# A change to a kernel

A Trainium2 kernel in raw Bass. Each change is traced through the code before it is run; then its result is given, and at the end why.

## The inputs

From the reference program:

~~~python
D_MODEL = 1024
BATCH = 1
SEQ = 2048
DEPTH = 1
MIX_W = 256
N_BRANCH = 4
CONV_A = 3
SC_HEADS = 4
POOL_WINDOWS = (2, 4, 8, 16)
POOL_GROUPS = len(POOL_WINDOWS)
POOL_GC = MIX_W // POOL_GROUPS
S5_GROUP_CH = 16
S5_GROUPS = MIX_W // S5_GROUP_CH
S5_STATE = 64
S5_EIG_CLIP = -1e-4
LRU_HEADS = 4
LRU_HD = MIX_W // LRU_HEADS
LRU_CONV = 4
LRU_C = 8.0
COLS_A = 3 * MIX_W
COLS_B = MIX_W
COLS_C = MIX_W
COLS_D = 2 * MIX_W
IN_COLS = COLS_A + COLS_B + COLS_C + COLS_D
N_GROUPS = 4
EXP_PER_GROUP = 8
N_EXPERTS = N_GROUPS * EXP_PER_GROUP
TOP_K = 2
D_EXPERT = 512
MOE_BLOCK = 128
EPS = 1e-6
kernel_name = "hybrid_gated_conv_pool_s5_rglru_hmoe"
~~~

The reference program's inputs, by name, type and shape:

~~~text
x: float32 [1, 2048, 1024]
norm1_g: float32 [1, 1024]
w_in: float32 [1, 1024, 1792]
conv_a_w: float32 [1, 3, 256]
pool_w: float32 [1, 4, 64, 64]
pool_b: float32 [1, 4, 64]
pool_scale: float32 [1, 256]
s5_lambda_re: float32 [1, 16, 64]
s5_lambda_im: float32 [1, 16, 64]
s5_log_step: float32 [1, 16]
s5_b_re: float32 [1, 16, 64, 16]
s5_b_im: float32 [1, 16, 64, 16]
s5_c_re: float32 [1, 16, 16, 64]
s5_c_im: float32 [1, 16, 16, 64]
s5_d: float32 [1, 256]
s5_glu_w: float32 [1, 256, 256]
s5_glu_b: float32 [1, 256]
lru_conv_w: float32 [1, 4, 256]
lru_conv_b: float32 [1, 256]
lru_wa: float32 [1, 4, 64, 64]
lru_ba: float32 [1, 4, 64]
lru_wx: float32 [1, 4, 64, 64]
lru_bx: float32 [1, 4, 64]
lru_lambda: float32 [1, 256]
merge_gate_w: float32 [1, 1024, 4096]
merge_gate_b: float32 [1, 4096]
branch_w: float32 [1, 4, 256, 1024]
w_out: float32 [1, 1024, 1024]
norm2_g: float32 [1, 1024]
router_group_w: float32 [1, 1024, 4]
router_group_b: float32 [1, 4]
router_expert_w: float32 [1, 1024, 32]
router_expert_b: float32 [1, 32]
expert_w1: float32 [1, 32, 1024, 512]
expert_w3: float32 [1, 32, 1024, 512]
expert_w2: float32 [1, 32, 512, 1024]
final_norm_g: float32 [1024]
~~~

## The kernel

This version passes the check below. Parts that the changes do not touch are left out, as marked.

~~~python
import math
from contextlib import ExitStack
import concourse.bass as bass
from concourse import mybir
F32 = mybir.dt.float32
F32R = mybir.dt.float32r
I32 = mybir.dt.int32
U32 = mybir.dt.uint32
ALU = mybir.AluOpType
ACT = mybir.ActivationFunctionType
AX = mybir.AxisListType
ds = bass.ds
P = 128
T = 2048
D = 1024
KD = D // P
TT = T // P
W = 256
NF = 14
NBR = 4
G, EPG = 4, 8
E = G * EPG
DE = 512
# ... lines 24 to 31 stand in the diff
GELU_C = 0.044715
GELU_S = math.sqrt(2.0 / math.pi)
MAGIC = 12582912.0
class Ring:
    def __init__(self, full, free, banks, uses):
        self.full, self.free, self.banks, self.uses = full, free, banks, list(uses)
        assert len(self.uses) % len(banks) == 0
        self.per = len(self.uses)
    def bank(self, use):
        return self.banks[self.uses.index(use) % len(self.banks)]
    def turn(self, use):
        return self.uses.index(use) + 1
class Steps:
    def __init__(self, eng, sem, per=0):
        self.eng, self.sem, self.per, self.n, self.base = eng, sem, per, 0, 0
    def trip(self, base):
        self.base, self.n = base, 0
    def mark(self, inst):
        inst.then_inc(self.sem, 1)
        self.n += 1
# ... lines 52 to 76 left out
def mix_branches(nc, io, dram, held_sems):
    CT = 512
# ... lines 79 to 85 left out
    with ExitStack() as ctx:
        def sb(name, shape, dt=F32):
            return ctx.enter_context(nc.sbuf_tensor(name, shape, dt))
        def sem(name):
            held_sems.append(nc.alloc_semaphore(name))
            return held_sems[-1]
# ... lines 92 to 94 left out
        for n, f in enumerate(SLOT_F):
# ... lines 96 to 133 left out
        xT = sb("xT", [P, KD, CT])
# ... lines 135 to 167 left out
        y_full, y_free, y_pre, y_sq, y_u, y_t, yg_full, glu_t = (sem("y_full"), sem("y_free"), sem("y_pre"), sem("y_sq"),
                                                               sem("y_poly"), sem("y_tanh"), sem("y_gelu"), sem("glu_tanh"))
        ys_full, ys_out = sem("ys_full"), [sem(f"ys_out{i}") for i in range(NBR)]
        passed = sem("mix_passed")
        block = ctx.enter_context(nc.Block())
        GPER, BPER = gr.per, br.per
        def held(eng, value):
            return value if isinstance(value, int) else eng.snap(value)
# ... lines 176 to 178 left out
        halves = [slice(64 * q, 64 * q + 64) for q in range(2)]
# ... lines 180 to 184 left out
        for q, rows in enumerate(halves):
# ... lines 186 to 198 left out
        def rotation_tables(eng, steps, s0, s1):
            k = 1
            n = s1 - s0
            while k < CT:
# ... lines 203 to 208 left out
                steps.link(eng.tensor_tensor(tcos[:, s0:s1, k:2 * k], t1, t2, ALU.subtract))
# ... lines 210 to 214 left out
        def _(sp):
# ... lines 216 to 219 left out
            def load_x(first):
                for t in range(TC):
                    sp.dma_start(xin[:, t], io["x"][0, ds(first + t * P, P), :]).then_inc(x_in[t], 16)
            def store_xT(first):
                sp.dma_start(dram["xT"][:, :, ds(first, CT)].rearrange("k p t -> p k t"), xT[:]).then_inc(xT_out, 16)
# ... lines 225 to 236 left out
            for i, nm in enumerate(("pool_w", "lru_wa", "lru_wx")):
# ... lines 238 to 246 left out
            for i, f in enumerate(FIRST_F):
                sp.wait_ge(gr.full, first_turn(0, f))
                load_win(i + NW)
            def trip(c, last):
# ... lines 251 to 262 left out
                if not last:
# ... lines 264 to 267 left out
                    for i, f in enumerate(FIRST_F):
                        sp.wait_ge(gr.full, gb + (first_turn(1, f) - PRE))
                        load_win(i + NW)
                for i, b in enumerate((1, 3, 0, 2)):
                    sp.wait_ge(ys_full, c8 + 2 * i + 2)
                    sp.sem_inc(passed, 1)
                    sp.dma_start(dram["ys"][b, :, :, ds(c * CT, CT)].rearrange("j p t -> p j t"), ys[:, b]).then_inc(ys_out[b], 16)
# ... lines 275 to 283 left out
        def _(pool):
# ... lines 285 to 293 left out
            with pool.Fori(0, CH) as c:
                for s in range(NS):
                    pool.wait_ge(rot_in, c * NS + s + 1)
                    pool.tensor_tensor(m[:, 0], m[:, 0], m[:, 1], ALU.add).then_inc(scan_d, 1)
                    pool.tensor_tensor(m[:, 2], m[:, 2], m[:, 3], ALU.subtract).then_inc(scan_d, 1)
# ... lines 299 to 301 left out
                    pool.tensor_tensor(hst[:, s % 2, 0], m[:, 4], m[:, 5], ALU.subtract).then_inc(pstep, 1)
                    pool.tensor_tensor(hst[:, s % 2, 1], m[:, 6], m[:, 7], ALU.add).then_inc(pstep, 1)
                    pool.wait_ge(pstep, c * 2 * NS + 2 * s + 2)
                    pool.sem_inc(passed, 1)
# ... lines 306 to 308 left out
        def _(act):
# ... lines 310 to 315 left out
            def scale_rows(c):
                act.wait_ge(rst_set, c + 1)
                for t in range(TC):
                    act.activation(xin[:, t], xin[:, t], ACT.Copy, scale=rst[:, t:t + 1]).then_inc(xh_full, 1)
            def copy_xT(c, base):
                act.wait_ge(xT_out, c * 16 + 16)
                for k in range(KD):
                    act.wait_ge(gr.full, base + k + 1)
                    act.activation(xT[:, k], gr.bank(("t", k))[:], ACT.Copy, scale=g1[:, k:k + 1]).then_inc(gr.free, 1)
            def evac_first(c):
                for f in FIRST_F:
                    act.wait_ge(gr.full, first_turn(c, f))
                    act.activation(DST[f], gr.bank(("f", f))[:], ACT.Copy).then_inc(gr.free, 1)
# ... lines 329 to 338 left out
            for i in range(2):
                for u in range(2):
                    act.activation(BT[i][:, u], ps[4 + i][:, u * P:(u + 1) * P], ACT.Copy).then_inc(pre_a, 1)
                    act.activation(CTr[i][:, u], ps[6 + i][:, u * P:(u + 1) * P], ACT.Copy,
                                   scale=(1.0 if i == 0 else -1.0)).then_inc(pre_a, 1)
            def trip(c, last):
                gb, c8 = held(act, c * GPER + PRE), held(act, c * 8)
                def evac(dst, f):
                    act.wait_ge(gr.full, gb + gr.turn(("f", f)))
                    act.activation(dst, gr.bank(("f", f))[:], ACT.Copy).then_inc(gr.free, 1)
                for n, f in enumerate(SLOT_F):
                    if f in (4, 5):
                        continue
                    if f in (12, 13):
                        act.wait_ge(gr.full, gb + gr.turn(("f", f)))
                        act.activation(lq[:, f - 12], gr.bank(("f", f))[:], ACT.Square).then_inc(lru_a, 1)
                    evac(DST[f], f)
                    if n == 3:
                        for j in range(2):
                            for i, nm in enumerate(("r", "i")):
                                act.wait_ge(gr.full, gb + gr.turn((nm, j)))
                                act.activation(lru[:, j, i], gr.bank((nm, j))[:], ACT.Tanh, scale=0.5,
                                               bias=vec[:, BA + i, j:j + 1]).then_inc(gr.free, 1)
                            act.wait_ge(gr.free, gb + gr.turn(("i", j)) + 2)
                            act.activation(lru[:, j, 2], lru[:, j, 0], ACT.Exp, scale=m4sp[:, j:j + 1],
                                           bias=m4sp[:, j:j + 1]).then_inc(astep, 1)
                            act.wait_ge(astep, c * 2 + j + 1)
                            act.activation(lru[:, j, 0], lru[:, j, 0], ACT.Tanh, scale=m4sp[:, j:j + 1],
                                           bias=m4sp[:, j:j + 1]).then_inc(lru_a, 1)
                            act.activation(lru[:, j, 3], lru[:, j, 2], ACT.Square).then_inc(lru_a, 1)
                    if n == 5:
                        for j in range(2):
                            act.wait_ge(gl_u, c * 2 + j + 1)
                            act.activation(lq[:, j], lq[:, j], ACT.Tanh, scale=GELU_S).then_inc(gl_t, 1)
                    if n == 7:
                        for j in range(2):
                            act.wait_ge(lru_q, c * 2 + j + 1)
                            act.activation(lru[:, j, 3], lru[:, j, 3], ACT.Sqrt, scale=-0.25).then_inc(lru_m, 1)
# ... lines 377 to 385 left out
                for j in range(2):
                    act.wait_ge(y_u, c * 2 + j + 1)
                    act.activation(yq[:, j], yq[:, j], ACT.Tanh, scale=GELU_S).then_inc(y_t, 1)
# ... lines 389 to 391 left out
                for j in range(2):
                    act.wait_ge(gr.full, gb + gr.turn(("glu", j)) - early)
                    act.activation(yq[:, j], gr.bank(("glu", j))[:], ACT.Tanh, scale=0.25,
# ... lines 395 to 402 left out
        def _(pe):
            def project(c, f, turn, ring):
# ... lines 405 to 407 left out
                for k in range(KD):
                    last = pe.matmul(ring.bank(("f", f))[:], win[:, i % NW, k], xT[:, k, :],
                                     start=(k == 0), stop=(k == KD - 1))
                last.then_inc(ring.full, 1)
            def turn_x(c, base):
                pe.wait_ge(xh_full, c * TC + TC)
                for k in range(KD):
                    pe.wait_ge(gr.free, base + k + 1)
                    for t in range(TC):
                        last = pe.transpose(gr.bank(("t", k))[:, t * P:(t + 1) * P], xin[:, t, k * P:(k + 1) * P], ident[:])
                    last.then_inc(gr.full, 1)
# ... lines 419 to 434 left out
            def trip(c, last_trip):
                gb, bb, sb_ = held(pe, c * GPER + PRE), held(pe, c * BPER), held(pe, c * NS)
                pe.wait_ge(gr.free, first_turn(c, 9) + 2)
                for n, f in enumerate(SLOT_F):
# ... lines 439 to 447 left out
                    if n == 3:
                        for j in range(2):
                            pe.wait_ge(xc_full, c * 2 + j + 1)
                            for i, nm in enumerate(("r", "i")):
                                pe.wait_ge(gr.free, gb + gr.turn((nm, j)))
                                pe.matmul(gr.bank((nm, j))[:], bd[:, 1 + i, j], xc[:, j], start=True, stop=True).then_inc(gr.full, 1)
                    if n == 7:
                        for j in range(2):
                            pe.wait_ge(pooled, c * 2 + j + 1)
                            pe.wait_ge(br.free, bb + br.turn(("pool", j)))
                            pe.matmul(br.bank(("pool", j))[:], bd[:, 0, j], ys[:, 1, j], start=True, stop=True).then_inc(br.full, 1)
                    if 2 <= n < NS + 2:
                        s = n - 2
                        u, q = s // 4, 32 * (s % 4)
                        if s % 4 == 0:
                            pe.wait_ge(y_free, c * 2 + u + 1)
# ... lines 464 to 481 left out
        def _(dve):
# ... lines 483 to 486 left out
            dve.sem_inc(y_free, 1)
# ... lines 488 to 598 left out
            dve.sem_inc(passed, 1)
            s = Steps(dve, dstep, DVE_STEPS)
            def trip(c, last):
# ... lines 602 to 655 left out
                def pool_mix():
# ... lines 657 to 659 left out
                    for j in range(2):
# ... lines 661 to 674 left out
                        dve.scalar_tensor_tensor(ys[:, 1, j], b[:, H:N], invw[:, j:j + 1], u[:, H:N], ALU.mult, ALU.subtract).then_inc(pooled, 1)
# ... lines 676 to 684 left out
                def conv_a(j):
                    stood(2 + j)
                    dve.wait_ge(br.full, bb + br.turn(("f", 4 + j)))
                    dve.tensor_tensor(va[:, j, 2:2 + CT], br.bank(("f", 4 + j))[:], bgcg[:, 2 + j], ALU.mult).then_inc(br.free, 1)
# ... lines 689 to 698 left out
                def y_in(u):
                    dve.wait_ge(y_full, cs + 4 * u + 4)
                    dve.scalar_tensor_tensor(yg[:, u], su[:, u], vec[:, SD, u:u + 1], yps[:], ALU.mult, ALU.add).then_inc(y_free, 1)
                    dve.wait_ge(y_free, c2 + u + 2)
# ... lines 703 to 746 left out
def merge_branches(nc, io, dram, logits, done_sems):
    TM = 512
# ... lines 749 to 755 left out
    PIECE = 4
    PIECES = (KD + 2 * NBR) // PIECE
    SU = NBR
    assert PIECES == MT == 4
    with ExitStack() as ctx:
        def sb(name, shape, dt=F32):
            return ctx.enter_context(nc.sbuf_tensor(name, shape, dt))
        def sem(name):
            return ctx.enter_context(nc.semaphore(name))
# ... lines 765 to 794 left out
        half_b, dstep, passed = sem("half_bias"), sem("m_dve_step"), sem("m_passed")
# ... lines 796 to 804 left out
        def _(sp):
            def load_piece(m, c):
                cols = ds(m * TM, TM)
# ... lines 808 to 832 left out
            with sp.Fori(0, TRIPS) as m:
# ... lines 834 to 838 left out
                def load_x(t):
                    sp.wait_ge(h_out[t % 2], 16 * (MT // 2) * m + 16 * (t // 2) + 16)
                    sp.dma_start(xr[:, t % 2], io["x"][0, ds(m * TM + t * P, P), :]).then_inc(x_in[t % 2], 16)
# ... lines 842 to 846 left out
                for t in range(MT):
# ... lines 848 to 851 left out
                    sp.dma_start(dram["h"][ds(m * TM + t * P, P), :], xr[:, t % 2]).then_inc(h_out[t % 2], 16)
                    sp.wait_ge(n_full, m8 + t + 1)
                    sp.dma_start(dram["xn"][ds(m * TM + t * P, P), :], xn[:, t % 2]).then_inc(n_out[t % 2], 16)
# ... lines 855 to 862 left out
        def _(pool):
# ... lines 864 to 869 left out
            with pool.Fori(0, TRIPS * KD) as i:
                pool.wait_ge(w_split, i * SU + 1)
                pool.dma_start(dram["y"][ds(i * FILL, FILL), :].rearrange("(p r) (q n) -> p (r q) n", r=2, n=256),
# ... lines 873 to 875 left out
        def _(act):
            act.sem_inc(g_free, 2)
            def piece_high(n, c):
                act.wait_ge(act_in[c % 2], n * 16)
                act.sem_inc(passed, 1)
                act.activation(act_hi[:, PIECE * c:PIECE * (c + 1)].rearrange("p k t -> p (k t)"), act_raw[:, c % 2],
                               ACT.Copy).then_inc(act_hi_set, 1)
            def weights_high(n, k):
                act.wait_ge(w_in[k], n * 32)
                act.sem_inc(passed, 1)
                act.activation(w_hi[:, k % 2].rearrange("p k n -> p (k n)"), w_raw[:, k].rearrange("p k n -> p (k n)"),
                               ACT.Copy).then_inc(w_hi_set, 1)
# ... lines 888 to 892 left out
            with act.Fori(0, TRIPS) as m:
                with act.Fori(0, KD) as d:
                    gb = act.snap(m * GPER + d * SU)
                    md = act.snap(m * KD + d)
                    for k in range(NBR):
# ... lines 898 to 900 left out
                        act.sem_inc(passed, 1)
                        act.activation(gt[:], gbank[k % 2][:], ACT.Tanh, scale=0.5, bias=mb[:, k, ds(d, 1)]).then_inc(g_free, 1)
                gb = act.snap(m * GPER + KD * SU)
                m8 = act.snap(m * MT)
# ... lines 905 to 908 left out
                def turn(t):
                    act.wait_ge(r_full, m8 + t + 1)
                    for h in range(2):
                        act.wait_ge(g_full, gb + 2 * t + h + 1)
                        act.activation(xnT[:, 4 * h:4 * h + 4, :].rearrange("p k t -> p (k t)"), gbank[h][:],
                                       ACT.Copy).then_inc(g_free, 1)
# ... lines 915 to 923 left out
        def _(pe):
            pe.sem_inc(r_full, 1)
            pe.wait_ge(idn, 1)
            with pe.Fori(0, TRIPS) as m:
                with pe.Fori(0, KD) as d:
                    base = pe.snap(m * GPER + d * SU)
                    first = pe.snap((m * KD + d) * SU)
                    pieces = pe.snap(m * PIECES + 1)
                    def product(bank, k, w_tiles, a_tile):
                        for kk in w_tiles:
# ... lines 934 to 936 left out
                            for w, x in ((w_hi, act_hi), (w_hi, act_lo), (w_lo, act_hi)):
                                last = pe.matmul(bank[:], w[:, k % 2, kk], x[:, a], start=(kk == w_tiles[0] and x is act_hi and w is w_hi),
                                                 stop=(kk == w_tiles[-1] and w is w_lo))
                        return last
                    for k in range(NBR):
                        pe.wait_ge(w_split, first + k + 1)
# ... lines 943 to 948 left out
                base = pe.snap(m * GPER + KD * SU)
                m8 = pe.snap(m * MT)
# ... lines 951 to 983 left out
        def _(dve):
# ... lines 985 to 987 left out
            def piece_low(n, c):
                dve.wait_ge(act_hi_set, n)
                hi = act_hi[:, PIECE * c:PIECE * (c + 1)].rearrange("p k t -> p (k t)")
                dve.tensor_tensor(act_lo[:, PIECE * c:PIECE * (c + 1)].rearrange("p k t -> p (k t)"), act_raw[:, c % 2],
                                  hi.bitcast(F32), ALU.subtract).then_inc(act_split, 1)
            def weights_low(n, k):
                dve.wait_ge(w_hi_set, n)
                hi, lo = (w[:, k % 2].rearrange("p k n -> p (k n)") for w in (w_hi, w_lo))
                dve.tensor_tensor(lo, w_raw[:, k].rearrange("p k n -> p (k n)"), hi.bitcast(F32), ALU.subtract).then_inc(w_split, 1)
# ... lines 997 to 1003 left out
            with dve.Fori(0, TRIPS) as m:
                with dve.Fori(0, KD) as d:
                    gb = dve.snap(m * GPER + d * SU)
                    s.trip(dve.snap(m * TRIP_DVE + d * STEP_DVE))
                    first = dve.snap((m * KD + d) * SU)
                    acc = merged[:, ds(d, 1), :].rearrange("p a t -> p (a t)")
                    for k in range(NBR):
                        weights_low(first + k + 2, (k + 1) % NBR)
# ... lines 1012 to 1019 left out
                gb = dve.snap(m * GPER + KD * SU)
                m8 = dve.snap(m * MT)
                s.trip(dve.snap(m * TRIP_DVE + KD * STEP_DVE))
# ... lines 1023 to 1030 left out
                def norm(t):
                    p = t % 2
                    one = slice(p, p + 1)
                    dve.wait_ge(sq_done, m8 + t + 2)
                    s.link(dve.tensor_scalar(msq[:, one], ssq[:, one], 1.0 / D, EPS, ALU.mult, ALU.add))
                    rsqrt_steps(dve, s, msq[:, one], rh[:, one], rst[:, one], rt[:, one])
# ... lines 1037 to 1039 left out
                    dve.scalar_tensor_tensor(xn[:, p], xr[:, p], rst[:, one], g2[:], ALU.mult, ALU.mult).then_inc(n_full, 1)
                def logit(t):
                    dve.wait_ge(r_full, m8 + t + 2)
                    dve.tensor_tensor(logits[:, ds(m8 + t, 1), :].rearrange("p a r -> p (a r)"), rps[:, 0:R], rb[:], ALU.add).then_inc(r_free, 1)
                pieces = dve.snap(m * PIECES + PIECES)
# ... lines 1045 to 1056 left out
def route(nc, logits, table, pos, wts, ends, wt):
    with ExitStack() as ctx:
        def sb(name, shape, dt=F32):
            return ctx.enter_context(nc.sbuf_tensor(name, shape, dt))
        def sem(name):
            return ctx.enter_context(nc.semaphore(name))
# ... lines 1063 to 1075 left out
        cnt, nb, nbi, nbe, e1 = (sb(f"rt_c{i}", [P, E]) for i in range(5))
# ... lines 1077 to 1088 left out
        def _(pool):
# ... lines 1090 to 1095 left out
            pool.iota(io_over[:], [[HB, NSTEP]], base=P, channel_multiplier=0, **kw).then_inc(consts, 1)
# ... lines 1097 to 1100 left out
            for i in range(4):
                wt.write_low13(pool, 0, i)
            wt.write_low2(pool, 0)
        @block.sync
        def _(sp):
            for i in range(4):
                wt.load13(sp, 0, i)
            wt.load2(sp, 0)
        @block.scalar
        def _(act):
# ... lines 1111 to 1114 left out
            for i in range(4):
                wt.write_high13(act, 0, i)
            wt.write_high2(act, 0)
# ... lines 1118 to 1130 left out
        def _(dve):
# ... lines 1132 to 1143 left out
            TTc(gd[:], lgG, bc(gmax[:], G), ALU.subtract).then_inc(d_ready, 1)
# ... lines 1145 to 1158 left out
            TTc(dd[:], m2[:], m1[:], ALU.subtract).then_inc(d2_ready, 1)
# ... lines 1160 to 1176 left out
            s.link(dve.memset(e1[:], 1.0))
            s.link(dve.tensor_tensor_scan(nbi[:], e1[:], nb[:], 0.0, ALU.mult, ALU.add))
            s.mark(dve.memset(ends[:, 0:1], 0))
            s.mark(dve.tensor_copy(ends[:, 1:E + 1], nbi[:]))
# ... lines 1181 to 1188 left out
            s.mark(dve.tensor_scalar(posq[:], pos[:], HB.bit_length() - 1, RANKS // HB - 1, ALU.logical_shift_right, ALU.bitwise_and))
# ... lines 1190 to 1195 left out
            s.link(TTc(blkf[:], blkf[:], backf[:], ALU.subtract))
            s.link(dve.scalar_tensor_tensor(slotf[:], backm[:], -float(HB), slotf[:], ALU.mult, ALU.add))
            s.link(TTc(ei[:], ei[:], blkf[:], ALU.add))
            s.link(dve.scalar_tensor_tensor(posf[:], ei[:], float(HB), slotf[:], ALU.mult, ALU.add))
# ... lines 1200 to 1207 left out
class ExpertWeights:
    def __init__(self, ctx, nc, io):
        def sb(name, shape, dt):
            return ctx.enter_context(nc.sbuf_tensor(name, shape, dt))
        def sem(name):
            return ctx.enter_context(nc.semaphore(name))
        self.io = io
        self.raw13, self.hi13, self.lo13 = (sb(f"w13_{n}", [P, 4, KD * P * 2], dt) for n, dt in (("raw", F32), ("hi", F32R), ("lo", F32R)))
        self.raw2, self.hi2, self.lo2 = (sb(f"w2_{n}", [P, FE, D], dt) for n, dt in (("raw", F32), ("hi", F32R), ("lo", F32R)))
        self.in13, self.in2 = [sem(f"w13_in{i}") for i in range(4)], sem("w2_in")
        self.last13, self.last2 = self.lo13, self.lo2
        self.high13, self.split13, self.high2, self.split2 = sem("w13_high"), sem("w13_split"), sem("w2_high"), sem("w2_split")
    def load13(self, eng, e, i):
        name, q = ("expert_w1", "expert_w3")[i // 2], KD * P // 2 * (i % 2)
        src = self.io[name][0, ds(e, 1), q:q + KD * P // 2, :].rearrange("o (k p) n -> p (o k) n", p=P)
        eng.dma_start(self.raw13[:, i].rearrange("p (k n) -> p k n", n=DE), src).then_inc(self.in13[i], 16)
    def load2(self, eng, e):
        eng.dma_start(self.raw2[:], self.io["expert_w2"][0, ds(e, 1)].rearrange("o (k p) n -> p (o k) n", p=P)).then_inc(self.in2, 16)
    def write_high13(self, act, e, i):
        act.wait_ge(self.in13[i], e * 16 + 16)
        act.activation(self.hi13[:, i], self.raw13[:, i], ACT.Copy).then_inc(self.high13, 1)
    def write_high2(self, act, e):
        act.wait_ge(self.in2, e * 16 + 16)
        for f in range(FE):
            act.activation(self.hi2[:, f], self.raw2[:, f], ACT.Copy).then_inc(self.high2, 1)
    def write_low13(self, eng, e, i):
        eng.wait_ge(self.high13, e * 4 + (i + 1))
        eng.tensor_tensor(self.lo13[:, i], self.raw13[:, i], self.hi13[:, i].bitcast(F32), ALU.subtract).then_inc(self.split13, 1)
    def write_low2(self, eng, e):
        for f in range(FE):
            eng.wait_ge(self.high2, e * 4 + (f + 1))
            eng.tensor_tensor(self.lo2[:, f], self.raw2[:, f], self.hi2[:, f].bitcast(F32), ALU.subtract).then_inc(self.split2, 1)
def run_experts(nc, dram, table, ends, wt):
    HC = 256
    with ExitStack() as ctx:
        def sb(name, shape, dt=F32):
            return ctx.enter_context(nc.sbuf_tensor(name, shape, dt))
        def sem(name):
# ... lines 1246 to 1258 stand in the diff
        idx_set, gathered, turned, x_high, x_split = sem("idx_set"), sem("gathered"), sem("x_turned"), sem("x_high"), sem("x_split")
# ... lines 1260 to 1266 stand in the diff
            def expert(e, split):
                b0 = eng.value_load(ends[0:1, ds(e, 1)], min_val=0, max_val=NB - 1)
                b1 = eng.value_load(ends[0:1, ds(e + 1, 1)], min_val=1, max_val=NB - 1)
                last = eng.snap(b1 - 1)
                with eng.If(b0 < last):
                    with eng.Fori(b0, last) as g:
                        half_block(g, e)
                block_of(last, e, split)
            with eng.Fori(0, E - 1) as e:
                expert(e, True)
# ... lines 1277 to 1287 stand in the diff
            def gather(g):
                pool.wait_ge(turned, g * 2 + 2)
                pool.sem_inc(passed, 1)
                pool.tensor_copy(idx[:], table[:, ds(g, 1)]).then_inc(idx_set, 1)
                pool.wait_ge(idx_set, g + 1)
                pool.sem_inc(passed, 1)
                pool.indirect_dma_start(xg[:], None, dram["xn"], bass.IndirectOffsetOnAxis(idx[:], 0)).then_inc(gathered, 16)
            def half_block(g, e):
                gather(g + 2)
            def one(g, e, split):
                gather(g + 2)
                if split:
                    wt.write_low2(pool, pool.snap(e + 1))
            gather(0)
            pool.memset(ident[:], 0.0).then_inc(idz, 1)
            pool.wait_ge(idz, 1)
            pool.affine_select(out=ident[:], in_=ident[:], compare_op=ALU.not_equal, fill=1.0, base=0,
                               pattern=[[-1, P]], channel_multiplier=1).then_inc(idn, 1)
            gather(1)
            over_blocks(pool, half_block, one)
            total = pool.value_load(ends[0:1, E:E + 1], min_val=1, max_val=NB - 1)
            pool.wait_ge(gathered, total * 16 + 32)
            pool.sem_inc(passed, 1)
        @block.tensor
        def _(pe):
            def turn_x(g, h):
                if h == 0:
                    pe.wait_ge(gathered, g * 16 + 16)
                for k in range(4):
                    last = pe.transpose(tbank[h][:, k * P:(k + 1) * P], xg[:, (4 * h + k) * P:(4 * h + k + 1) * P], ident[:])
                last.then_inc(turned, 1)
            def turn_h(g, j):
                pe.wait_ge(gated, g * 2 + (j + 4))
# ... lines 1321 to 1368 stand in the diff
            pe.sem_inc(y_ps, 1)
            pe.wait_ge(idn, 1)
            turn_x(0, 0)
            turn_x(0, 1)
# ... lines 1373 to 1383 stand in the diff
            act.sem_inc(y_free, 3)
            act.sem_inc(h_high, 1)
            for n in range(2):
# ... lines 1387 to 1434 stand in the diff
                for n in range(2):
                    act.wait_ge(y_ps, g * 2 + (n + 2))
                    act.wait_ge(y_out[n], g * 16 + 16)
                    act.activation(ysb[:, n], ybank[n][:], ACT.Copy, scale=0.5).then_inc(y_free, 1)
                    act.wait_ge(y_free, g * 2 + (n + 4))
                    act.dma_start(dram["y"][ds(act.snap(g + e) * HB, P), n * 512:(n + 1) * 512], ysb[:, n]).then_inc(y_out[n], 16)
                if nxt is not None:
                    wt.write_high2(act, nxt)
            high_x(0, 0)
            high_x(0, 1)
            over_blocks(act, half_block, one)
            total = act.value_load(ends[0:1, E:E + 1], min_val=1, max_val=NB - 1)
            for n in range(2):
                act.wait_ge(y_out[n], total * 16 + 16)
            act.sem_inc(passed, 1)
        @block.vector
        def _(dve):
            dve.memset(hg[:], 0.0).then_inc(gated, 1)
            dve.wait_ge(gated, 1)
            dve.sem_inc(gated, 2)
            dve.sem_inc(h_split, 1)
            def gate(g):
                dve.wait_ge(tanh_d, g + 1)
                dve.scalar_tensor_tensor(gg[:], th[:], 1.0, gate_ps[:], ALU.add, ALU.mult).then_inc(gate_d, 1)
            def gate_up(g, j):
# ... lines 1460 to 1502 stand in the diff
                if nxt is not None:
# ... lines 1504 to 1514 stand in the diff
            low_x(0, 0)
            low_x(0, 1)
            over_blocks(dve, half_block, one)
def combine(nc, io, dram, pos, wts, out):
    with ExitStack() as ctx:
        def sb(name, shape, dt=F32):
            return ctx.enter_context(nc.sbuf_tensor(name, shape, dt))
        def sem(name):
            return ctx.enter_context(nc.semaphore(name))
        B, Q = 8, 2
        y = [sb(f"cy{k}", [P, B, D]) for k in range(2)]
        h = sb("ch", [P, B, D])
        o = sb("co", [P, B, D])
        sqj = sb("csq", [P, 2, D])
        fg = sb("fg", [P, D])
        ssq, msq, rst, rh, rt = (sb(f"c_st{i}", [P, B]) for i in range(5))
        idx = sb("cidx", [P, 2, TT], I32)
        y_in = [sem(f"cy_in{b}") for b in range(B)]
        h_in, o_out = ([sem(f"{n}{b}") for b in range(B // Q)] for n in ("ch_in", "co_out"))
        fg_in, acc, sq, done, step = sem("fg_in"), sem("c_sums"), sem("c_squares"), sem("c_done"), sem("c_steps")
# ... lines 1535 to 1537 left out
        def _(sp):
            def load_h(i):
                sp.dma_start(h[:, i % B], dram["h"][i * P:(i + 1) * P, :]).then_inc(h_in[i % B // Q], 16)
# ... lines 1541 to 1552 left out
        def _(pool):
# ... lines 1554 to 1556 left out
            for i in range(TT):
# ... lines 1558 to 1560 left out
                for k in range(2):
                    pool.indirect_dma_start(y[k][:, b], None, dram["y"], bass.IndirectOffsetOnAxis(idx[:, k, i:i + 1], 0)).then_inc(y_in[b], 16)
# ... lines 1563 to 1571 left out
        def _(dve):
# ... lines 1573 to 1580 left out
            def norms(q):
                first = q * Q
                four = slice(first % B, first % B + Q)
                dve.wait_ge(sq, first + Q)
# ... lines 1585 to 1587 left out
                for i in range(first, first + Q):
# ... lines 1589 to 1598 left out
def trunk(nc, io, out):
    dram = {
        "xT": nc.dram_tensor("xn1_feature_major", [KD, P, T], F32, kind="Internal").ap(),
        "ys": nc.dram_tensor("branches", [NBR, 2, P, T], F32, kind="Internal").ap(),
        "h": nc.dram_tensor("residual", [T, D], F32, kind="Internal").ap(),
        "xn": nc.dram_tensor("xn2", [T, D], F32, kind="Internal").ap(),
        "y": nc.dram_tensor("expert_rows", [(NB + E) * HB, D], F32, kind="Internal").ap(),
    }
    with ExitStack() as ctx:
        wts = ctx.enter_context(nc.sbuf_tensor("wts", [P, TT, 2], F32))
        pos = ctx.enter_context(nc.sbuf_tensor("pos", [P, TT, 2], I32))
        table = ctx.enter_context(nc.sbuf_tensor("table", [P, NB + 2], I32))
        ends = ctx.enter_context(nc.sbuf_tensor("ends", [P, E + 1], I32))
        mix_sems = []
        mix_branches(nc, io, dram, mix_sems)
        with nc.sbuf_tensor("logits", [P, TT, R], F32) as logits:
            merge_branches(nc, io, dram, logits, mix_sems)
            with ExitStack() as weights_ctx:
                wt = ExpertWeights(weights_ctx, nc, io)
                route(nc, logits, table, pos, wts, ends, wt)
                run_experts(nc, dram, table, ends, wt)
        combine(nc, io, dram, pos, wts, out)
# ... lines 1621 to 1624 left out
def kernel(**inputs):
# ... lines 1626 to 1631 left out
    for name in _INS:
        a = _np.ascontiguousarray(inputs[name])
        arrays[f"in_{name}_dram"] = a
        io[name] = nc.dram_tensor(f"in_{name}_dram", a.shape, _mybir.dt.from_np(a.dtype), kind="ExternalInput").ap()
# ... lines 1636 to 1639 left out
~~~

## The check

Each version is built for the chip and then run in the instruction-level simulator with its race detector on. The run must end, and the outputs must be finite and agree with the reference within bounds. A version can fail by a data race, a semaphore race, a deadlock, NaN or inf, wrong values, a read of memory that it has not written, or a refusal by the build. The simulator fills memory that was never written with NaN and refuses most reads of bytes that still belong to an earlier tile.

## Change 1, to the kernel above

~~~diff
--- before.py
+++ after.py
@@ -24,8 +24,6 @@
 FE = DE // P
 R = G + E
 HB = P // 2
-PARTS = 5
-BOTH, HIGH, LOW = slice(0, P), slice(HB, HB + P), slice(HB + P, HB + 2 * P)
 NSTEP = (T - P) // HB
 NB = 94
 EPS = 1e-6
@@ -1246,13 +1244,16 @@
             return ctx.enter_context(nc.semaphore(name))
         ps = [ctx.enter_context(nc.psum_tensor(f"exps{i}", [P, 512], F32)) for i in range(8)]
         tbank, gate_ps, up_ps, tail_ps, ybank = ps[0:2], ps[2], ps[3:5], ps[5], ps[6:8]
-        hbank = (tail_ps, gate_ps)
+        hbank, half_ps = (tail_ps, gate_ps), (up_ps[0], up_ps[1])
         xg = sb("xg", [P, D])
-        xT = sb("xT_parts", [P, KD, PARTS * HB], F32R)
+        x_hi, x_lo = sb("xT_hi", [P, KD, P], F32R), sb("xT_lo", [P, KD, P], F32R)
+        xT = sb("xT_half", [P, KD, HB])
         idx = sb("idx", [P, 1], I32)
         th, gg, hg = sb("th", [P, DE]), sb("gg", [P, DE]), sb("hg", [P, 2, HC])
-        hT = sb("hT_parts", [P, FE, PARTS * HB], F32R)
-        hrow, yrow = (sb(n, [HB, 2, 512]) for n in ("h_high_rows", "y_high_rows"))
+        h_hi, h_lo = sb("hT_hi", [P, FE, P], F32R), sb("hT_lo", [P, FE, P], F32R)
+        hT = sb("hT_half", [P, FE, HB])
+        up_row = sb("up_rows", [HB, 2, HC])
+        yhalf = sb("y_half", [P, 512])
         ysb = sb("ysb", [P, 2, 512])
         ident = sb("x_ident", [P, P])
         idz, idn = sem("x_ident_zero"), sem("x_ident_set")
@@ -1260,7 +1261,7 @@
         h_ps, tanh_d, gate_d, gated = sem("h_psum"), sem("h_tanh"), sem("h_gate"), sem("h_gated")
         h_turned, h_high, h_split = sem("h_turned"), sem("h_high"), sem("h_split")
         y_ps, y_free, y_out = sem("y_psum"), sem("y_read"), [sem(f"y_out{i}") for i in range(2)]
-        high_set, sum_set, y_high_set, x_both = sem("h_high_set"), sem("h_sum_set"), sem("y_high_set"), sem("x_both")
+        up_set, x_plain, raw_read, half_tanh_d, half_gate_d = sem("up_rows_set"), sem("x_plain"), sem("raw_read"), sem("half_tanh"), sem("half_gate")
         passed = sem("x_passed")
         block = ctx.enter_context(nc.Block())
         def over_blocks(eng, half_block, block_of):
@@ -1277,11 +1278,20 @@
             expert(E - 1, False)
         @block.sync
         def _(sp):
+            sp.sem_inc(raw_read, 3)
             with sp.Fori(0, E - 1) as e:
+                blocks = sp.value_load(ends[0:1, ds(e + 1, 1)], min_val=1, max_val=NB - 1)
                 for i in range(4):
                     sp.wait_ge(wt.split13, e * 4 + (i + 1))
+                    if i == 0:
+                        sp.sem_inc(passed, 1)
+                        sp.wait_ge(raw_read, blocks * 2)
+                        sp.sem_inc(passed, 1)
                     wt.load13(sp, e + 1, i)
                 sp.wait_ge(wt.split2, e * 4 + 4)
+                sp.sem_inc(passed, 1)
+                sp.wait_ge(raw_read, blocks * 2 + 1)
+                sp.sem_inc(passed, 1)
                 wt.load2(sp, e + 1)
         @block.gpsimd
         def _(pool):
@@ -1321,48 +1331,70 @@
                 for c in range(2):
                     last = pe.transpose(hbank[j][:, c * P:(c + 1) * P], hg[:, j, c * P:(c + 1) * P], ident[:])
                 last.then_inc(h_turned, 1)
-            def expand(bank, w, cols, e4, products):
-                for k in range(KD):
-                    if k % 4 == 0:
-                        pe.wait_ge(wt.split13, e4 + (2 * w + k // 4 + 1))
-                    part = slice(k % 4 * DE + cols.start, k % 4 * DE + cols.stop)
-                    for n, (x, weights) in enumerate(products(xT, k, wt.hi13, wt.lo13)):
-                        last = pe.matmul(bank[:, 0:cols.stop - cols.start], x, weights[:, 2 * w + k // 4, part],
-                                         start=(k + n == 0), stop=(k == KD - 1 and weights is wt.last13))
-                last.then_inc(h_ps, 1)
-            def contract(g, f, products):
+            def expand(g, e4):
+                pe.wait_ge(x_split, g * 2 + 2)
+                for bank, w, first, n in ((gate_ps, 0, 0, DE), (up_ps[0], 1, 0, HC), (up_ps[1], 1, HC, HC)):
+                    for k in range(KD):
+                        if k % 4 == 0:
+                            pe.wait_ge(wt.split13, e4 + (2 * w + k // 4 + 1))
+                        cols = slice(k % 4 * DE + first, k % 4 * DE + first + n)
+                        for i, (x, weights) in enumerate(((x_hi, wt.hi13), (x_hi, wt.lo13), (x_lo, wt.hi13))):
+                            last = pe.matmul(bank[:, 0:n], x[:, k], weights[:, 2 * w + k // 4, cols],
+                                             start=(k + i == 0), stop=(k == KD - 1 and i == 2))
+                    last.then_inc(h_ps, 1)
+            def contract(g, f):
                 if f % 2 == 0:
                     pe.wait_ge(h_split, g * 2 + (f // 2 + 2))
                 for c in range(2):
                     if f == 0:
                         pe.wait_ge(y_free, g * 2 + (c + 2))
-                    for n, (x, weights) in enumerate(products(hT, f, wt.hi2, wt.lo2)):
-                        last = pe.matmul(ybank[c][:], x, weights[:, f, c * 512:(c + 1) * 512],
-                                         start=(f + n == 0), stop=(f == FE - 1 and weights is wt.last2))
+                    for i, (x, weights) in enumerate(((h_hi, wt.hi2), (h_hi, wt.lo2), (h_lo, wt.hi2))):
+                        last = pe.matmul(ybank[c][:], x[:, f], weights[:, f, c * 512:(c + 1) * 512],
+                                         start=(f + i == 0), stop=(f == FE - 1 and i == 2))
                     if f == FE - 1:
                         last.then_inc(y_ps, 1)
-            def products_of(g, e4, products):
-                expand(gate_ps, 0, slice(0, DE), e4, products)
+            def half_expand(g, e1):
+                pe.wait_ge(x_plain, g * 2 + 2)
+                pe.sem_inc(h_ps, 1)
                 for j in range(2):
-                    expand(up_ps[j], 1, slice(j * HC, (j + 1) * HC), e4, products)
+                    for k in range(KD):
+                        cols = slice(k % 4 * DE + j * HC, k % 4 * DE + (j + 1) * HC)
+                        for w in range(2):
+                            if j == 0 and k % 4 == 0:
+                                pe.wait_ge(wt.in13[2 * w + k // 4], e1 * 16)
+                            last = pe.matmul(half_ps[j][w * HB:(w + 1) * HB, 0:HC], xT[:, k], wt.raw13[:, 2 * w + k // 4, cols],
+                                             start=(k == 0), stop=(k == KD - 1))
+                    last.then_inc(h_ps, 1)
+            def half_contract(g, f, e1):
+                if f == 0:
+                    pe.wait_ge(y_free, g * 2 + 3)
+                    pe.wait_ge(wt.in2, e1 * 16)
+                if f % 2 == 0:
+                    pe.wait_ge(h_split, g * 2 + (f // 2 + 2))
+                for c in range(2):
+                    last = pe.matmul(ybank[0][c * HB:(c + 1) * HB, :], hT[:, f], wt.raw2[:, f, c * 512:(c + 1) * 512],
+                                     start=(f == 0), stop=(f == FE - 1))
+                    if f == FE - 1:
+                        last.then_inc(y_ps, 1)
+            def half_block(g, e1):
+                half_expand(g, e1)
+                turn_h(g, 0)
+                turn_x(g + 1, 0)
+                turn_x(g + 1, 1)
+                for f in range(FE):
+                    if f == 1:
+                        turn_h(g, 1)
+                    half_contract(g, f, e1)
+            def one(g, e4):
+                expand(g, e4)
                 turn_h(g, 0)
                 turn_x(g + 1, 0)
                 turn_x(g + 1, 1)
                 pe.wait_ge(wt.split2, e4 + 4)
-                contract(g, 0, products)
-                turn_h(g, 1)
-                for f in range(1, FE):
-                    contract(g, f, products)
-            def block_products(parts, k, hi, lo):
-                return (parts[:, k, HIGH], hi), (parts[:, k, LOW], hi), (parts[:, k, HIGH], lo)
-            def half_products(parts, k, hi, lo):
-                return (parts[:, k, BOTH], hi), (parts[:, k, BOTH], lo)
-            def half_block(g, e4):
-                pe.wait_ge(x_both, g * 2 + 2)
-                products_of(g, e4, half_products)
-            def one(g, e4):
-                pe.wait_ge(x_split, g * 2 + 2)
-                products_of(g, e4, block_products)
+                for f in range(FE):
+                    if f == 1:
+                        turn_h(g, 1)
+                    contract(g, f)
             pe.sem_inc(turned, 2)
             pe.sem_inc(h_ps, 2)
             pe.sem_inc(h_turned, 1)
@@ -1373,11 +1405,11 @@
             with pe.Fori(0, E) as e:
                 b0 = pe.value_load(ends[0:1, ds(e, 1)], min_val=0, max_val=NB - 1)
                 b1 = pe.value_load(ends[0:1, ds(e + 1, 1)], min_val=1, max_val=NB - 1)
-                e4 = pe.snap(e * 4)
+                e4, e1 = pe.snap(e * 4), pe.snap(e + 1)
                 final = pe.snap(b1 - 1)
                 with pe.If(b0 < final):
                     with pe.Fori(b0, final) as g:
-                        half_block(g, e4)
+                        half_block(g, e1)
                 one(final, e4)
         @block.scalar
         def _(act):
@@ -1387,48 +1419,54 @@
                 act.sem_inc(y_out[n], 16)
             def high_x(g, h):
                 act.wait_ge(turned, g * 2 + (h + 3))
-                act.activation(xT[:, 4 * h:4 * h + 4, HIGH], tbank[h][:].rearrange("p (k t) -> p k t", t=P), ACT.Copy).then_inc(x_high, 1)
+                act.activation(x_hi[:, 4 * h:4 * h + 4].rearrange("p k t -> p (k t)"), tbank[h][:], ACT.Copy).then_inc(x_high, 1)
             def tanh(g):
                 act.wait_ge(h_ps, g * 3 + 3)
                 act.activation(th[:], gate_ps[:], ACT.Tanh, scale=0.5).then_inc(tanh_d, 1)
-            def half_tanh(g):
-                act.wait_ge(h_ps, g * 3 + 3)
-                act.activation(hrow[:, 0], gate_ps[HB:P, :], ACT.Copy).then_inc(high_set, 1)
-                act.wait_ge(sum_set, g * 3 + 1)
-                act.activation(th[0:HB], gate_ps[0:HB, :], ACT.Tanh, scale=0.5).then_inc(tanh_d, 1)
-            def high_rows(g, j):
+            def high_h(g, j):
+                act.wait_ge(h_turned, g * 2 + (j + 2))
+                act.activation(h_hi[:, 2 * j:2 * j + 2].rearrange("p f t -> p (f t)"), hbank[j][:, 0:HC], ACT.Copy).then_inc(h_high, 1)
+            def half_tanh(g, j):
                 act.wait_ge(h_ps, g * 3 + (j + 4))
-                act.activation(hrow[:, 1, j * HC:(j + 1) * HC], up_ps[j][HB:P, 0:HC], ACT.Copy).then_inc(high_set, 1)
-            def high_h(g, j, n):
+                act.activation(th[0:HB, j * HC:(j + 1) * HC], half_ps[j][0:HB, 0:HC], ACT.Tanh, scale=0.5).then_inc(half_tanh_d, 1)
+                act.activation(up_row[:, j], half_ps[j][HB:P, 0:HC], ACT.Copy).then_inc(up_set, 1)
+            def half_h(g, j):
                 act.wait_ge(h_turned, g * 2 + (j + 2))
-                act.activation(hT[:, 2 * j:2 * j + 2, HIGH][:, :, 0:n], hbank[j][:, 0:HC].rearrange("p (f t) -> p f t", t=P)[:, :, 0:n],
-                               ACT.Copy).then_inc(h_high, 1)
+                act.activation(hT[:, 2 * j:2 * j + 2], hbank[j][:, 0:HC].rearrange("p (f t) -> p f t", t=P)[:, :, 0:HB],
+                               ACT.Copy).then_inc(h_split, 1)
             def half_block(g, e):
-                half_tanh(g)
-                high_rows(g, 0)
-                high_rows(g, 1)
-                high_h(g, 0, HB)
+                half_tanh(g, 0)
+                half_tanh(g, 1)
+                act.sem_inc(raw_read, 1)
+                half_h(g, 0)
                 high_x(g + 1, 0)
                 high_x(g + 1, 1)
-                high_h(g, 1, HB)
+                half_h(g, 1)
+                act.sem_inc(h_high, 2)
+                act.sem_inc(tanh_d, 1)
+                act.wait_ge(y_ps, g * 2 + 3)
+                act.sem_inc(raw_read, 1)
+                act.wait_ge(y_out[0], g * 16 + 16)
+                act.sem_inc(passed, 1)
+                act.wait_ge(y_out[1], g * 16 + 16)
+                act.activation(yhalf[:], ybank[0][:], ACT.Copy, scale=0.5).then_inc(y_free, 1)
+                act.sem_inc(y_free, 1)
+                act.wait_ge(y_free, g * 2 + 5)
                 for n in range(2):
-                    act.wait_ge(y_ps, g * 2 + (n + 2))
-                    act.activation(yrow[:, n], ybank[n][HB:P, :], ACT.Copy, scale=0.5).then_inc(y_high_set, 1)
-                for n in range(2):
-                    act.wait_ge(y_free, g * 2 + (n + 4))
-                    act.dma_start(dram["y"][ds(act.snap(g + e) * HB, HB), n * 512:(n + 1) * 512], ysb[0:HB, n]).then_inc(y_out[n], 16)
+                    act.dma_start(dram["y"][ds(act.snap(g + e) * HB, HB), n * 512:(n + 1) * 512], yhalf[n * HB:(n + 1) * HB]).then_inc(y_out[n], 16)
             def one(g, e, split):
                 nxt = act.snap(e + 1) if split else None
                 tanh(g)
                 if nxt is not None:
                     for i in range(2):
                         wt.write_high13(act, nxt, i)
-                act.sem_inc(high_set, 3)
-                act.sem_inc(y_high_set, 2)
-                high_h(g, 0, P)
+                act.sem_inc(raw_read, 2)
+                act.sem_inc(half_tanh_d, 2)
+                act.sem_inc(up_set, 2)
+                high_h(g, 0)
                 high_x(g + 1, 0)
                 high_x(g + 1, 1)
-                high_h(g, 1, P)
+                high_h(g, 1)
                 if nxt is not None:
                     for i in range(2, 4):
                         wt.write_high13(act, nxt, i)
@@ -1460,43 +1498,30 @@
                 dve.wait_ge(gate_d, g + 1)
                 dve.wait_ge(h_ps, g * 3 + (j + 4))
                 dve.tensor_tensor(hg[:, j], gg[:, j * HC:(j + 1) * HC], up_ps[j][:, 0:HC], ALU.mult).then_inc(gated, 1)
-            def half_gate(g):
-                dve.wait_ge(high_set, g * 3 + 1)
-                dve.tensor_tensor(gate_ps[0:HB, :], gate_ps[0:HB, :], hrow[:, 0], ALU.add).then_inc(sum_set, 1)
-                dve.wait_ge(tanh_d, g + 1)
-                dve.wait_ge(sum_set, g * 3 + 1)
-                dve.scalar_tensor_tensor(gg[0:HB], th[0:HB], 1.0, gate_ps[0:HB, :], ALU.add, ALU.mult).then_inc(gate_d, 1)
-            def half_gate_up(g, j):
-                cols = slice(j * HC, (j + 1) * HC)
-                dve.wait_ge(high_set, g * 3 + (j + 2))
-                dve.tensor_tensor(up_ps[j][0:HB, 0:HC], up_ps[j][0:HB, 0:HC], hrow[:, 1, cols], ALU.add).then_inc(sum_set, 1)
-                dve.wait_ge(gate_d, g + 1)
-                dve.wait_ge(sum_set, g * 3 + (j + 2))
-                dve.tensor_tensor(hg[0:HB, j], gg[0:HB, cols], up_ps[j][0:HB, 0:HC], ALU.mult).then_inc(gated, 1)
-            def low_h(g, j, n):
+            def low_h(g, j):
                 dve.wait_ge(h_high, g * 2 + (j + 2))
-                hi = hT[:, 2 * j:2 * j + 2, HIGH][:, :, 0:n]
-                lo = hT[:, 2 * j:2 * j + 2, LOW if n == P else slice(0, HB)]
-                dve.tensor_tensor(lo, hbank[j][:, 0:HC].rearrange("p (f t) -> p f t", t=P)[:, :, 0:n], hi.bitcast(F32),
-                                  ALU.subtract).then_inc(h_split, 1)
+                hi, lo = (t[:, 2 * j:2 * j + 2].rearrange("p f t -> p (f t)") for t in (h_hi, h_lo))
+                dve.tensor_tensor(lo, hbank[j][:, 0:HC], hi.bitcast(F32), ALU.subtract).then_inc(h_split, 1)
             def low_x(g, h):
                 dve.wait_ge(x_high, g * 2 + (h + 1))
                 turned_x = tbank[h][:].rearrange("p (k t) -> p k t", t=P)
-                hi, lo, lo_half = (xT[:, 4 * h:4 * h + 4, part] for part in (HIGH, LOW, slice(0, HB)))
-                dve.tensor_tensor(lo_half, turned_x[:, :, 0:HB], hi[:, :, 0:HB].bitcast(F32), ALU.subtract).then_inc(x_both, 1)
-                dve.tensor_tensor(lo, turned_x, hi.bitcast(F32), ALU.subtract).then_inc(x_split, 1)
+                dve.tensor_copy(xT[:, 4 * h:4 * h + 4], turned_x[:, :, 0:HB]).then_inc(x_plain, 1)
+                hi, lo = (t[:, 4 * h:4 * h + 4].rearrange("p k t -> p (k t)") for t in (x_hi, x_lo))
+                dve.tensor_tensor(lo, tbank[h][:], hi.bitcast(F32), ALU.subtract).then_inc(x_split, 1)
+            def half_gate(g, j):
+                cols = slice(j * HC, (j + 1) * HC)
+                gated_ps = half_ps[j][0:HB, HC:2 * HC]
+                dve.wait_ge(half_tanh_d, g * 2 + (j + 1))
+                dve.wait_ge(up_set, g * 2 + (j + 1))
+                dve.scalar_tensor_tensor(gated_ps, th[0:HB, cols], 1.0, half_ps[j][0:HB, 0:HC], ALU.add, ALU.mult).then_inc(half_gate_d, 1)
+                dve.wait_ge(half_gate_d, g * 2 + (j + 1))
+                dve.tensor_tensor(hg[0:HB, j], gated_ps, up_row[:, j], ALU.mult).then_inc(gated, 1)
             def half_block(g, e):
-                half_gate(g)
-                half_gate_up(g, 0)
-                half_gate_up(g, 1)
-                low_h(g, 0, HB)
+                half_gate(g, 0)
+                half_gate(g, 1)
+                dve.sem_inc(gate_d, 1)
                 low_x(g + 1, 0)
                 low_x(g + 1, 1)
-                low_h(g, 1, HB)
-                for n in range(2):
-                    dve.wait_ge(y_high_set, g * 2 + (n + 1))
-                    dve.wait_ge(y_out[n], g * 16 + 16)
-                    dve.scalar_tensor_tensor(ysb[0:HB, n], ybank[n][0:HB, :], 0.5, yrow[:, n], ALU.mult, ALU.add).then_inc(y_free, 1)
             def one(g, e, split):
                 nxt = dve.snap(e + 1) if split else None
                 gate(g)
@@ -1504,11 +1529,11 @@
                     wt.write_low13(dve, nxt, 0)
                 gate_up(g, 0)
                 gate_up(g, 1)
-                dve.sem_inc(sum_set, 3)
-                low_h(g, 0, P)
+                dve.sem_inc(half_gate_d, 2)
+                low_h(g, 0)
                 low_x(g + 1, 0)
                 low_x(g + 1, 1)
-                low_h(g, 1, P)
+                low_h(g, 1)
                 if nxt is not None:
                     for i in range(1, 4):
                         wt.write_low13(dve, nxt, i)
~~~

### Trace

1. The hunks, in order.
- Constants: `PARTS`, `BOTH`, `HIGH` and `LOW` go; `HB` stays.
- Buffers: the parts tiles split into `x_hi/x_lo/h_hi/h_lo` (F32R). New F32 tiles are `xT`, `hT`, `up_row`, `yhalf`. `half_ps` aliases `up_ps`.
- Semaphores: four removed; `up_set`, `x_plain`, `raw_read`, `half_tanh_d`, `half_gate_d` added.
- sync: `raw_read` gates the reloads of `raw13` and `raw2`.
- PE: `half_expand`/`half_contract` multiply raw fp32 weights, two 64-row products per bank; `one` keeps the three-term split.
- ACT: new `half_tanh`, `half_h`, one `yhalf` copy, balancing `sem_inc`s.
- DVE: new `half_gate`; `low_x` adds a copy into `xT`; balancing `sem_inc`s.

2. Space and operands. Removed per partition: 10240+5120+4096+4096 = 23552 bytes. Added: 8192+2048+4096+1024+2048+2048 = 19456. The sum shrinks. Semaphores grow by one; the total cannot be formed. `half_ps[j][w*HB:(w+1)*HB, 0:HC]` starts at partition 0 or 64, with 64 stationary columns and 256 moving ones; `ybank[0][c*HB:(c+1)*HB, :]` moves 512. Both fit one bank, and both matmul operands are F32. The scalar_tensor_tensor takes `th` from SBUF and one PSUM tensor; the next op takes `gated_ps` and the SBUF `up_row`. Neither takes two PSUM tensors, and the PSUM write is fp32.

3. Two open groups per bank: does the `start` of w=1 erase the bits of w=0? The Trainium skill's PSUM page states that on trn2 the clear covers the bank only on the 32-partition quadrants the output writes. w=0 owns quadrants 0–1 and w=1 owns 2–3, so the sums survive. The same holds for c=0 and c=1 in `ybank[0]`.

4. Layout. For k, `raw13[:, 2*w + k//4]` with columns `k%4*DE + j*HC` gives w1 for w=0 and w3 for w=1, matching `load13`. Gate lands in rows 0–63 and up in rows 64–127. `half_tanh` reads the former, `up_row` the latter. The product (tanh+1)·gate·up is doubled silu, halved by `scale=0.5` on `yhalf`. Row half n of `yhalf` holds output columns n*512, as the DMA stores them.

5. Can sync overwrite raw weights that PE still reads? `raw_read` starts at 3 and each block adds 2. Let expert e end at b1, its last half block being g=b1-2. That block starts at 3+2(b1-2) = 2b1-1. Its first increment gives 2b1, after ACT waited `h_ps >= 3g+5`, which is the last `half_expand` matmul. `blocks * 2` therefore closes `raw13`; loads i=1..3 follow on the same queue. The second increment follows `act.wait_ge(y_ps, g * 2 + 3)` and gives 2b1+1, matching the `raw2` wait. With b0=0 and b1=1 the value 3 already covers 2 and 3. With b1=4 the last half is g=2: 7, then 8, then 9. Correct throughout.

6. Does PE see the right expert? `e1*16` equals (e+1)*16, the count after load e. Load e+1 cannot start before step 5's waits, so its increments cannot fill this count. For e=0, the loads in `route` give 16. For the last expert, E*16 comes from sync trip E-2.

7. Circular wait? `one(e)` on ACT needs load e+1, which needs only what comes before `one(e)`: the `raw_read` counts of the initial 3 and of the earlier blocks, and splits made in `one(e-1)` (for expert 0, in `route`). Within a half block: `half_expand` → `half_tanh` → `half_gate` → `turn_h(g,0)` → `half_h(g,0)` → contract f=0 → `turn_h(g,1)` → `half_h(g,1)` → rest → `y_ps`. `turn_x(g+1)` feeds `high_x`, then `low_x`. No edge points backwards.

8. `h_ps` starts at 2. In a half block `pe.sem_inc(h_ps, 1)` gives 3g+3, the matmuls 3g+4 and 3g+5, matching `g*3+(j+4)`. Could that sequencer increment stand in for a late matmul of block g-1? PE passed `turn_h(g-1, 1)`, whose `gated` wait follows DVE's read of that product. It cannot.

9. The other counts.
- `gated`: 3+2g, then 2g+4 and 2g+5, as `turn_h` asks.
- `h_split`: 1+2g, raised by ACT in halves and DVE in `one`; PE waits for 2g+2 and 2g+3 and separates the blocks.
- `h_high`: 1+2g; the half adds 2 by `sem_inc`, after earlier copies were consumed by `low_h`.
- `tanh_d`/`gate_d`: one per block of either kind.
- `half_tanh_d`/`up_set`/`half_gate_d`: two per block; waits are 2g+1 and 2g+2.
- `x_plain`/`x_split`: two per block, as `low_x` always runs both.

10. `y_free` deserves care: `act.sem_inc(y_free, 1)` may fire before the `yhalf` activation ends, making 2g+4 early. A following `one(g+1)` waits for exactly `(g+1)*2+2` at c=0 before writing `ybank[0]`. Is the read then unordered? PE first waits `h_split >= 2(g+1)+2`. That needs `low_h(g+1,0)`, which needs `high_h(g+1,0)`. ACT issues `high_h` only after its own `act.wait_ge(y_free, g * 2 + 5)`, which needs both increments. So the activation is complete by then. A following half waits for 2(g+1)+3 outright.

11. `tbank[1]`: a half waits only for `x_plain`, while the `x_lo` subtraction still reads the bank. `turn_x(g+1,1)` comes after `turn_h(g,0)`, whose `gated` count is raised by a DVE instruction behind that subtraction. The skill's tensor page calls the VectorE queue strict FIFO, and its vector page has the next op start only once the pipe empties, unless it is not held. In addition `half_gate` waits on its own `half_gate_d` before `gated`. The order holds.

12. Reuse of the remaining buffers.
- `xT`, `x_hi`, `x_lo` for g+1 follow `turned`, which PE raises after the expand; the skill says matmuls complete in program order.
- `hT` is rewritten after `h_turned` of the next block, behind all contracts.
- `th`, `up_row` and `hg` are rewritten after `h_ps` of the next block, behind `gated`.
- Upper rows of `hg` are zero from the memset or finite from an earlier `one`.
- `yhalf` is rewritten after both `y_out` reach 16g+16.
- `hbank` readers reach PE through `h_split`.

13. Bank conflicts. DVE's write to `gated_ps` follows `up_set`, so ACT has left that bank; PE is then on the other bank or past both. `ybank[0]` is read after `y_ps` has its final count.

14. Weighing. No fault was found. Riskiest are PE's reads of `raw13`/`raw2` against the next load, closed by `sp.wait_ge(raw_read, blocks * 2)` and its +1 partner, and the early `y_free` increment, closed by ACT's `g * 2 + 5` wait. Residual doubt lies in how strictly the detector treats mixed increments. The forecast is a pass.

Verdict before the run: it passes the check (chance of passing: 82 in 100).

### Result

The version passed the check. It also gave the right result on a Trainium2 chip.

## Why change 1 passed

A near version deadlocked:

~~~text
DeadlockException: Deadlock detected!
simulate(): machine quiescent with 12 timeline(s) still parked — deadlock:
  Core 0: SP waits for ACT, ACT waits for SP.
  The program has branches, so an instruction said to be still to come may never run.
  Core 0: SP is stuck at I-6244 (FusedRegOps, just before kernel.py:1221): raw_read (Sem140) is 0 and must be >= 3. ACT I-4991 (EventSemaphore, just before kernel.py:1429) adds 1 on each pass of its loop, and ACT is stuck in that loop at I-5058; 3 more instructions would add to it.
[cut]
~~~

From that version to this one (the hunks that bear on the fault; 4 others are left out):

~~~diff
--- before.py
+++ after.py
@@ -1278,14 +1279,18 @@
         @block.sync
         def _(sp):
+            sp.sem_inc(raw_read, 3)
             with sp.Fori(0, E - 1) as e:
                 blocks = sp.value_load(ends[0:1, ds(e + 1, 1)], min_val=1, max_val=NB - 1)
-                read = sp.snap(blocks * 2 - e * 2)
                 for i in range(4):
                     sp.wait_ge(wt.split13, e * 4 + (i + 1))
                     if i == 0:
-                        sp.wait_ge(raw_read, read + 1)
+                        sp.sem_inc(passed, 1)
+                        sp.wait_ge(raw_read, blocks * 2)
+                        sp.sem_inc(passed, 1)
                     wt.load13(sp, e + 1, i)
                 sp.wait_ge(wt.split2, e * 4 + 4)
-                sp.wait_ge(raw_read, read + 2)
+                sp.sem_inc(passed, 1)
+                sp.wait_ge(raw_read, blocks * 2 + 1)
+                sp.sem_inc(passed, 1)
                 wt.load2(sp, e + 1)
         @block.gpsimd
@@ -1454,4 +1461,5 @@
                     for i in range(2):
                         wt.write_high13(act, nxt, i)
+                act.sem_inc(raw_read, 2)
                 act.sem_inc(half_tanh_d, 2)
                 act.sem_inc(up_set, 2)
~~~

The easiest place to break is sync's reload of `raw13` and `raw2`. `split13` and `split2` for expert e are raised in `one` of the expert before (for expert 0, in `route`), so only `raw_read` holds the reload back until the half blocks' raw matmuls have read those tiles. The deciding rule comes from the code's counts: a wait needs a total that its own expert can reach without the load it guards.

In the passing version `sp.sem_inc(raw_read, 3)` starts the count and every block adds 2, `one` included through `act.sem_inc(raw_read, 2)`. An expert whose last block ends at `blocks` has its last half block raise 2·blocks, then 2·blocks+1, exactly the two thresholds. With no half block at blocks = 1, the initial 3 covers both 2 and 3.

The near version started at 0, added only in half blocks, and waited for `read + 1` with `read = blocks * 2 - e * 2`. Half blocks through expert e supply 2·blocks-2e-2; the wait asks 2·blocks-2e+1, always 3 too many. The message shows this: `raw_read` is 0 and must be >= 3, the case e = 0, blocks = 1. ACT at I-5058 is likely waiting in `write_high13` for the load that sync withholds; the message does not print that instruction's wait.

The trace in hindsight. Step 5 decided it: it recounted `raw_read` for blocks = 1 and blocks = 4 and found both thresholds met inside the same expert. Step 7 then placed the load of e+1 behind only what comes before `one(e)`. The simulator pass settles the detector doubt left in step 14, and the right result on the chip was also observed. Step 11 leans on VectorE ordering together with the `half_tanh_d` and `half_gate_d` waits. No step needed a left-out line for its finding.

To carry over. When a reload waits on a count raised only by some kinds of block, work out the total available at each wait, including an expert with none of those blocks, and confirm that nothing behind the guarded load must supply the rest.
